# A change to a kernel

A Trainium2 kernel in Tile. Each change is traced through the code before it is run; then its result is given, and at the end why.

## The inputs

From the reference program:

~~~python
D_MODEL = 1024
BATCH = 1
SEQ = 256
DEPTH = 2
GRID_W = 64
CTX_LEN = 256
ATT_HEADS = 8
ATT_KV_HEADS = 2
ATT_HEAD_DIM = 64
ATT_GROUP = ATT_HEADS // ATT_KV_HEADS
WINDOW = 128
ATT_BLOCK = 128
ATT_SPAN = ATT_BLOCK + 2 * WINDOW
ROPE_THETA = 10000.0
ML_HEADS = 4
ML_QK_DIM = 64
ML_V_DIM = 128
ML_CHUNK = 64
ML_CONV = 5
GATE_CAP = 15.0
ATT_WIDTH = ATT_HEADS * ATT_HEAD_DIM
ATT_KV_WIDTH = ATT_KV_HEADS * ATT_HEAD_DIM
ML_QK_WIDTH = ML_HEADS * ML_QK_DIM
ML_WIDTH = ML_HEADS * ML_V_DIM
ML_GATES = 4 * ML_HEADS
MIX_WIDTH = ATT_WIDTH + ML_WIDTH
SPLIT_SIZES = (ATT_WIDTH, ATT_KV_WIDTH, ATT_KV_WIDTH, ML_QK_WIDTH, ML_QK_WIDTH, ML_WIDTH, ML_WIDTH, ML_GATES)
IN_WIDTH = ATT_WIDTH + 2 * ATT_KV_WIDTH + 2 * ML_QK_WIDTH + 2 * ML_WIDTH + ML_GATES
FFN_DIM = 2816
N_EXPERTS = 8
TOP_K = 2
EPS = 1e-6
HEAD_DIM = 64
N_MIX_HEADS = D_MODEL // HEAD_DIM
CONV_WIDTH = D_MODEL // 4
CONV_GROUPS = CONV_WIDTH // HEAD_DIM
RET_HEADS = (N_MIX_HEADS - CONV_GROUPS) // 2
def setup_inputs(seed=0):
    out = dict(first_inputs(seed))
    for name, value in second_inputs(seed + 1).items():
        if name != "x":
            out[name + "_2"] = value
    return out
def setup_inputs(seed=0):
    import zlib
    import numpy as np
    out = dict(_drawn_inputs(seed))
    spreads = {}
    factors = {'norm1_g': 3.488,
     'norm2_g': 3.143,
     'conv_b': 7.092,
     'attn_sink': 8.0,
     'g_att': 5.706,
     'g_ml': 7.583,
     'b_router': 8.0,
     'rel_bias_2': 5.198}
    for name, (base, spread) in spreads.items():
        noise = np.random.default_rng([zlib.crc32(name.encode()), seed]).standard_normal(out[name].shape)
        drawn = base * np.exp(spread * noise) if base else spread * noise
        out[name] = jnp.asarray(drawn.astype(out[name].dtype))
    for name, factor in factors.items():
        out[name] = (out[name] * factor).astype(out[name].dtype)
    return out
~~~

## The kernel

This version passes the check below. Parts that the changes do not touch are left out, as marked.

~~~python
from contextlib import ExitStack, contextmanager
import numpy as np
import concourse.bass as bass
import concourse.tile as tile
from concourse import mybir
from concourse.bass import ds
from concourse._compat import with_exitstack
F32 = mybir.dt.float32
F32R = mybir.dt.float32r
BF = mybir.dt.bfloat16
I32 = mybir.dt.int32
U32 = mybir.dt.uint32
# ... lines 13 to 17 left out
KC = 8
S = 256
T = 512
FF = 2816
NFC = FF // 128
NEG = -1.0e30
ALPHA = (2.0 * 2) ** 0.25
# ... lines 25 to 47 left out
NCB = _o
# ... lines 49 to 56 left out
def constants():
# ... lines 58 to 65 left out
    one = np.ones((128, 128), f)
# ... lines 67 to 72 left out
    P = np.zeros((128, 128), f)
# ... lines 74 to 94 left out
    P = np.zeros((128, 128), f)
    for m in range(128):
        b, d = divmod(m, 64)
        if d < 32:
            P[b * 64 + d + 32, m] = -1
        else:
            P[b * 64 + d - 32, m] = 1
    put2("rot_p", P)
# ... lines 103 to 129 left out
def piece_list(name):
# ... lines 131 to 141 left out
    if name == "ffn_w2":
        return [(k0, n, [(c * 256, 256)]) for k0, n in ((0, 8), (8, 8), (16, 6)) for c in range(4)]
    if name == "exp_w13":
        return [(k0, 4, [(c * 256, 256), (FF + c * 256, 256)]) for c in range(11) for k0 in (0, 4)]
# ... lines 146 to 159 left out
    if name == "w_down_2":
        return [(k0, n, [(c * 256, 256)]) for c in range(4) for k0, n in ((0, 8), (8, 8), (16, 6))]
    raise KeyError(name)
def piece_offsets(name):
    out, o = [], 0
    for k0, n, cols in piece_list(name):
        w = n * sum(c[1] for c in cols)
        out.append((o, n, w // n))
        o += 128 * w
    return out, o
def lay(name, w):
    parts = []
    for k0, n, cols in piece_list(name):
        rows = w[k0 * 128:(k0 + n) * 128].reshape(n, 128, -1)
        p = np.concatenate([rows[:, :, c:c + m] for c, m in cols], 2) if len(cols) > 1 else \
            rows[:, :, cols[0][0]:cols[0][0] + cols[0][1]]
        parts.append(p.transpose(1, 0, 2).reshape(-1))
    return np.concatenate(parts)
@with_exitstack
def tile_kernel(ctx, tc, A, out, dbg=None, stop=None, mark=lambda s: None):
    nc = tc.nc
    V, SC, PE, GP = nc.vector, nc.scalar, nc.tensor, nc.gpsimd
# ... lines 182 to 185 left out
    cst = ctx.enter_context(tc.tile_pool(name="cst", bufs=1))
    ring = ctx.enter_context(tc.tile_pool(name="ring", bufs=1))
    ps = ctx.enter_context(tc.tile_pool(name="ps", bufs=1, space=PSUM))
    dram = ctx.enter_context(tc.tile_pool(name="dr", bufs=1, space=bass.MemoryType.DRAM))
    NB = {"A": 2, "S": 3, "T": 2, "P": 1}
    turn = [0]
    def bank(tag="A"):
        return ps.tile([128, 512], F32, name="bk" + tag, tag=tag, bufs=NB[tag])
    def bank2():
        turn[0] += 1
        return bank("ASS"[turn[0] % 3])
# ... lines 197 to 202 left out
    def C(n, lo=0, hi=None):
# ... lines 204 to 217 left out
    def slot(kind, dt):
        which = 1 if kind == "raw" else 2
        turn = seq[kind] % sum(r[which] for r in rings)
        seq[kind] += 1
        for r in rings:
            if turn < r[which]:
                if r[0] is None:
                    return xT[:, :, S:]
                return r[0].tile([128, 2048 if kind == "raw" else 1024], dt, name=kind, tag=kind, bufs=r[which])
            turn -= r[which]
    def load(name, i, layer=None):
# ... lines 229 to 232 left out
        if name.startswith("exp"):
            if tuple(raw.shape) == (128, 2048):
# ... lines 235 to 243 left out
    ahead, split, expert_at, copied = {}, {}, {}, [None]
    def prefetch(name, i, layer=None):
        ahead[name, i, layer] = load(name, i, layer)
    def piece(name, i, layer=None, room=None):
# ... lines 248 to 252 left out
        for k in range(0, n, g):
# ... lines 254 to 258 left out
            if name.startswith("exp"):
                r = raw[:, k * w // 256:(k * w + m) // 256, :]
                h3, l3 = [t.rearrange("p (a b) -> p a b", b=256) for t in (hi, lo)]
                copied[0] = SC.copy(h3, r)
                V.tensor_sub(l3, r, h3.bitcast(F32))
            else:
                r = raw[:, k * w:k * w + m]
                SC.copy(hi[:, :m], r)
                V.tensor_sub(lo[:, :m], r, hi[:, :m].bitcast(F32))
            for j in range(0, m, w):
                H.append(hi[:, j:j + w])
                L.append(lo[:, j:j + w])
        return H, L
    def whole(name, i, layer):
        return (ahead.pop((name, i, layer), None) or load(name, i, layer))[0]
    def mm3(o, wh, wl, xh, xl, start, stop):
# ... lines 275 to 280 stand in the diff
        return PE.matmul(o, tl, wh, start=False, stop=stop)
    def hilo(hi, lo, src, scale=None):
        SC.copy(hi, src)
        V.tensor_sub(lo, src, hi.bitcast(F32))
    cur = {}
    def t2k(name, dt=F32):
        return cur["w"].tile([128, 512], dt, name=name, tag="t2k", bufs=cur["n2"])
    def t1k(name, dt=F32):
        return cur["w"].tile([128, 256], dt, name=name, tag="t1k", bufs=cur["n1"])
    def big(name, shape=(4, T), dt=F32R):
        return cur["b"].tile([128] + list(shape), dt, name=name, tag="big", bufs=cur["nb"])
    @contextmanager
    def phase(name, nb, n2, n1):
        with tc.tile_pool(name=name, bufs=1, reuse_waits="tile") as p:
# ... lines 295 to 309 left out
    def mod_piece(l, i, prompt=True):
        got = []
        def products():
            p = bank()
            raw, n, w = got
            for k in range(KC):
                j, kc = k % 4, 2 * (k % 4) + k // 4
                PE.matmul(p[32 * j:32 * j + 32, :256], cond[:, kc, :], raw[:, kc * w:(kc + 1) * w],
                          start=k < 4, stop=k >= 4)
            turn_mods()
            g = ring.tile([128, 256], F32, name="modr", tag="modr", bufs=1)
            SC.copy(g, p[:, :256])
            def turn():
# ... lines 323 to 326 left out
                V.tensor_reduce(m, p2.rearrange("p (j g r) -> p j r g", j=2, g=4)[:, :, 0:2, :], axis=AX, op=ALU.add)
                bm = vcol("b_mod", 48 * l + 2 * i, 2)
                V.tensor_add(m, m, bm[:, :, None].to_broadcast([128, 2, 2]))
            turns.append(turn)
            if prompt:
                turn_mods()
        return 1, lambda: got.extend(ahead.pop(("w_mod", i, l), None) or load("w_mod", i, l)), products
# ... lines 334 to 338 left out
    def mod_scale(l, which, g):
# ... lines 340 to 342 left out
        gv = vcol(g, 8 * l, 8)[:, :, None].to_broadcast([128, KC, 2])
        V.scalar_tensor_tensor(a, mod[l][:, j:j + 8, :], 1.0, gv, op0=ALU.add, op1=ALU.mult)
        return a, mod[l][:, j - 8:j, :]
    def rstd_of(o, p, eps):
        t = rows("sq", o.shape[-1])
        a = SC.activation(o, p, AF.Abs_reciprocal_sqrt, bias=small[:, eps:eps + 1])
        V.scalar_tensor_tensor(t, p, EPS[eps], o, op0=ALU.add, op1=ALU.mult)
        V.scalar_tensor_tensor(t, t, -0.5, o, op0=ALU.mult, op1=ALU.mult)
        return a, V.scalar_tensor_tensor(o, t, 1.5, o, op0=ALU.add, op1=ALU.mult)
    def early_table(src):
        SC.activation(small[:, 4:5], src[:, 0:1], AF.Abs_reciprocal_sqrt, bias=small[:, 0:1])
    def rows(name, N):
        return ring.tile([128, 512], F32, name=name, tag=name, bufs=2 if name == "sq" else 1)[:, :N]
    def act_pair():
        out = []
        for nm in ("acth", "actl"):
            t = [big(nm), big(nm)]
            out.append([t[c // 4][:, c % 4, :] for c in range(KC)])
# ... lines 361 to 366 left out
    def adaln(N, a=None, b=None, full=None, idle=False):
        xa, seen, P, acc = [], [], [], []
        def chunk(c):
            if a is not None and not xa:
                xa.extend([full[:, c, :] for c in range(KC)] if full is not None else big8("xa"))
            sq = rows("sq" if seen or idle else "rstd", N)
            SC.activation(sq, xT[:, c, :N], AF.Square, scale=1.0 / 32.0)
            if idle:
                if not seen:
                    P.append(bank("T")[:, :N])
                PE.matmul(P[0], ones, sq, start=not seen, stop=len(seen) == KC - 1)
                return seen.append(c)
            if not seen:
                acc.append(sq)
            elif len(seen) < KC - 1:
                V.tensor_add(acc[0], acc[0], sq)
            seen.append(c)
            if len(seen) == KC - 3:
                early_table(sq)
            if len(seen) == KC - 1:
                P.append(bank("T")[:, :N])
                PE.matmul(P[0], ones, acc[0], start=True, stop=False)
            elif len(seen) == KC:
                PE.matmul(P[0], ones, sq, start=False, stop=True)
            for s, h in halves(N) if a is not None else []:
                SC.activation(xa[c][:, h], xT[:, c, h], AF.Copy, scale=a[:, c, s:s + 1])
        def factor():
            r = rows("rstd", N)
            rstd_of(r, P[0], 0)
            return r
        def rest(then=None):
            r = factor()
            hi, lo = (None, None) if full is not None else act_pair()
            for c in range(KC):
                V.tensor_mul(xa[c][:, :N], xa[c][:, :N], r)
                for s, h in halves(N):
                    if full is not None:
                        SC.activation(xa[c][:, h], xa[c][:, h], AF.Identity, bias=b[:, c, s:s + 1])
                        continue
                    SC.activation(hi[c][:, h], xa[c][:, h], AF.Identity, bias=b[:, c, s:s + 1])
                    V.scalar_tensor_tensor(lo[c][:, h], xa[c][:, h], b[:, c, s:s + 1], hi[c][:, h].bitcast(F32),
                                           op0=ALU.add, op1=ALU.subtract)
                if then:
                    then(c)
            return hi, lo
        return chunk, factor, rest
    def residual(l, c, p, N, j):
        for s in range(N // S):
            V.scalar_tensor_tensor(xT[:, c, s * S:(s + 1) * S], p[:, s * S:(s + 1) * S], mod[l][:, j + c, s:s + 1],
                                   xT[:, c, s * S:(s + 1) * S], op0=ALU.mult, op1=ALU.add)
    def gemm_fm(wh, wl, j, hi, lo, t0, N, p=None, start=True, stop=True, k0=0):
        if p is None:
# ... lines 419 to 424 stand in the diff
    def runner():
        flight = []
        def run(units, jobs):
            flat = []
            for i, jb in enumerate(jobs):
                if i == 0:
                    flat.append((0, jb[1]))
                for k, f in enumerate(jb[2:]):
                    flat.append((jb[0], f))
                    if k == 0 and i + 1 < len(jobs):
                        flat.append((0, jobs[i + 1][1]))
            total = sum(c for c, _ in flat)
            done = 0
            for k, u in enumerate(units):
                flight.append(u)
# ... lines 440 to 447 left out
    def token_mixing(l, last, hi, lo, after):
        NX = S if last else T
        mx = cur["b"]
        if True:
# ... lines 452 to 469 left out
            def tmpm(tag, w=512, bufs=2, dt=F32):
                return mx.tile([128, w], dt, name=tag, tag=tag, bufs=bufs)
# ... lines 472 to 477 left out
            for kc in range(KC):
                for t in range(4):
                    mm3t(pv[t], hi[kc][:, t * 128:(t + 1) * 128], lo[kc][:, t * 128:(t + 1) * 128],
                         w[0][kc], w[1][kc], kc == 0, kc == KC - 1)
            for t in range(4):
                SC.copy(vtok[:, t, :], pv[t][:, :128])
                V.tensor_add(gsm[:, t, :], pv[t][:, 128:144], bg)
                SC.copy(vm[:, t, 0, 0:128], pv[t][:, 144:272])
                SC.copy(vm[:, t, 1, 0:56], pv[t][:, 272:328])
# ... lines 487 to 490 left out
            def gates():
# ... lines 492 to 496 left out
                fl = mx.tile([128, 4, 2, 4], F32, name="fl")
                fd = mx.tile([128, 4, 2, 4], F32, name="fd")
                V.tensor_scalar(IG, t4[:, :, :, 0, :], 15.0, None, op0=ALU.mult)
                V.tensor_scalar(fd, t4[:, :, :, 1, :], 15.0, None, op0=ALU.mult)
                SC.activation(fy, fd, AF.Exp, scale=-1.0)
                V.tensor_scalar(fu, fy, 1.0, None, op0=ALU.add)
                SC.activation(fl, fu, AF.Ln)
                V.tensor_scalar(fd, fu, -1.0, None, op0=ALU.add)
# ... lines 505 to 507 left out
                V.scalar_tensor_tensor(LF, fl, -1.0, fd, op0=ALU.mult, op1=ALU.subtract)
# ... lines 509 to 527 left out
            def conv_chunk(c, p, streams):
# ... lines 529 to 531 left out
                SC.copy(ci[:, n0:n0 + ns, 2:258], p.rearrange("p (s t) -> p s t", t=S))
# ... lines 533 to 535 left out
                for k in range(1, 5):
                    V.scalar_tensor_tensor(y, ci[:, n0:n0 + ns, k:k + 256], w(k), y, op0=ALU.mult, op1=ALU.add)
                th_ = t2k("ct")[:, :ns * S].rearrange("p (s t) -> p s t", t=S)
                SC.activation(th_, y, AF.Tanh, scale=0.5)
                V.scalar_tensor_tensor(qk[:, c, n0:n0 + ns, :], th_, 1.0, y, op0=ALU.add, op1=ALU.mult)
            ssm = mx.tile([128, 4, 4], F32, name="ssm")
            MF, MB = C("MF"), C("MB")
            def mlstm_head(st, h):
# ... lines 544 to 546 left out
                def weights():
# ... lines 548 to 552 left out
                    for d in range(2):
                        B = bp[:, d * 256:(d + 1) * 256]
                        lf = [LF[:, 2 * st + sc, d, h:h + 1].to_broadcast([128, 128]) for sc in range(2)]
# ... lines 556 to 564 left out
                        for sc in range(2):
                            V.scalar_tensor_tensor(E[:, o + sc * 128:o + sc * 128 + 128], B[:, sc * 128:sc * 128 + 128],
                                                   a[sc], m, op0=ALU.add, op1=ALU.add)
# ... lines 568 to 570 left out
                        V.scalar_tensor_tensor(E, sp[:, 128 * d:128 * d + 384], 1.0 / 32.0, E, op0=ALU.mult, op1=ALU.mult)
                        W.append(E)
                    if st == 0:
                        for d in range(2):
# ... lines 575 to 577 left out
                            V.scalar_tensor_tensor(q2[b, :], qT, 1.0 / 32.0, eb[b, :], op0=ALU.mult, op1=ALU.mult)
                            qx.append(q2)
                def sums():
                    for t in range(2):
                        p = bank("T")
                        for d in range(2):
# ... lines 584 to 589 left out
                            if st == 0:
                                ops.append((qx[d][b, t * 128:(t + 1) * 128], CA[b, c, d, :]))
# ... lines 592 to 601 left out
                        V.scalar_tensor_tensor(hh, ov[:, 1, :128], r[:, 1:2], hf, op0=ALU.mult, op1=ALU.add)
# ... lines 603 to 610 left out
            def attend(g, qt, st):
                NK = 512 if st == 0 else 256
                k0 = 0 if st == 0 else 256
# ... lines 614 to 618 left out
                def unit(t, i):
                    hold = {}
                    u = 4 * t + i
                    def scores():
# ... lines 623 to 632 left out
                        P = hold["P"] = t2k("P")
# ... lines 634 to 714 left out
            wh, wl = piece("w_in", 5, l)
# ... lines 716 to 746 left out
            mh, ml = act_pair()
# ... lines 748 to 807 left out
        for i, n in ((0, 2), (2, 1), (3, 1)):
            w = [piece("w_out", i + j, l) for j in range(n)]
            P = [bank2()[:, :NX] for _ in range(2 * n)]
            for k in (4, 0):
                for c in range(2 * n):
                    wh, wl = w[c // 2]
# ... lines 814 to 821 left out
    with phase("main", 10, 5, 3) as main:
        cbm.append(main.tile([128, NCB - NC1], F32, name="cbm"))
# ... lines 824 to 828 left out
        chunk, factor, _ = adaln(T)
# ... lines 830 to 833 left out
        hi, lo = act_pair()
# ... lines 835 to 868 left out
        hi, lo = nxt[2]()
        for k0, n in ((0, 8), (8, 8), (16, 6)):
            G = []
            for i in range(k0 // 2, (k0 + n) // 2):
                w = [piece("ffn_w1", i), piece("ffn_w3", i)]
                if i == 0:
                    P4 = [bank2() for _ in range(4)]
                    for kc in range(KC):
                        for m in range(4):
                            wh, wl = w[m // 2]
# ... lines 879 to 894 left out
            for c in range(4):
                wh, wl = piece("ffn_w2", (0 if k0 == 0 else 4 if k0 == 8 else 8) + c)
# ... lines 897 to 909 left out
        hi, lo = nxt[2]()
# ... lines 911 to 921 left out
    with phase("moe", 0, 3, 0) as mp:
# ... lines 923 to 939 left out
        GP.dma_start(br, bass.AP(tensor=A["b_router"].tensor, offset=A["b_router"].offset, ap=[[1, 8], [1, 1]]))
        for i in range(NPRE):
            prefetch("exp_w13", i, 0)
        pl = bank("S")
# ... lines 944 to 1066 left out
        last, made, hg = [None], [None], [None, None]
# ... lines 1068 to 1075 left out
        def slots(e):
# ... lines 1077 to 1081 left out
            ws = mp.tile([128, 1], F32, name="ws", bufs=3)
# ... lines 1083 to 1086 left out
            OT = mp.tile([128, S], F32R, name="OT", bufs=3)
            SC.copy(OT, p[:, :S])
# ... lines 1089 to 1097 left out
        def many(e):
            GT, yb = [], []
            def up(i):
                p = bank()
                s = mp.tile([128, 256], F32, name="s", bufs=2)
                g = mp.tile([128, 256], F32, name="g", bufs=2)
                for k in range(2):
                    wh, wl = piece("exp_w13", 2 * i + k, e)
                    for kc in range(4):
                        at[0] = mm3t(p, hg[0][:, 0, 4 * k + kc, :], hg[0][:, 1, 4 * k + kc, :], wh[kc], wl[kc],
                                     k == 0 and kc == 0, k == 1 and kc == 3)
# ... lines 1109 to 1115 left out
                gh_ = mp.tile([128, 256], F32R, name="gh", bufs=11)
                gl_ = mp.tile([128, 256], F32R, name="gl", bufs=11)
                hilo(gh_, gl_, pt[:, :256])
                GT.append((gh_, gl_))
            def down(i):
                if i == 0:
                    yb.extend(bank("S") for _ in range(2))
                wh, wl = piece("exp_w2", i, e)
                for c in range(2):
                    gh_, gl_ = GT[i][0][:, c * 128:(c + 1) * 128], GT[i][1][:, c * 128:(c + 1) * 128]
                    for q in range(2):
                        at[0] = mm3t(yb[q], gh_, gl_, wh[c][:, q * 512:(q + 1) * 512], wl[c][:, q * 512:(q + 1) * 512],
                             i == 0 and c == 0, i == 10 and c == 1)
                turned()
            def done(ws, OT):
                yh = mp.tile([128, D], F32R, name="yh")
                yl = mp.tile([128, D], F32R, name="yl")
                for q in range(2):
                    sl, y = slice(q * 512, (q + 1) * 512), yb[q]
                    SC.activation(yh[:, sl], y, AF.Copy, scale=ws)
                    V.scalar_tensor_tensor(yl[:, sl], y, ws, yh[:, sl].bitcast(F32), op0=ALU.mult, op1=ALU.subtract)
                return e, yh, yl, OT
            return up, down, done
        def few(e):
            GT, yb = [], []
            def up(i, ahead_of=None):
                n = min(2, 11 - i)
                p = bank()
                s = mp.tile([128, 256], F32, name="s", bufs=2)
                g = mp.tile([128, 256], F32, name="g", bufs=2)
                for m in range(n):
                    pm_ = p[:, m * 256:(m + 1) * 256]
                    for k in range(2):
                        raw = whole("exp_w13", 2 * (i + m) + k, e)
                        for kc in range(4):
                            for h in range(2):
                                at[0] = PE.matmul(pm_[64 * h:64 * h + 64, :].rearrange("p (m c) -> p m c", m=2),
                                          hg[1][:, (4 * k + kc) * 64:(4 * k + kc + 1) * 64],
                                          raw[:, 2 * kc:2 * kc + 2, h * 128:(h + 1) * 128],
                                          start=k == 0 and kc == 0, stop=k == 1 and kc == 3)
# ... lines 1156 to 1164 left out
                gw = mp.tile([128, 256], F32, name="gw", bufs=6)
                GT.extend(gw[:, m * 128:(m + 1) * 128] for m in range(n))
                def turn():
# ... lines 1168 to 1170 left out
                    SC.copy(gw[:, :n * 128], pt[:, :n * 128])
                later.append(turn)
                if e == 7 and i == 10:
                    early_table(s)
            def down(i):
                if i == 0:
                    yb.append(bank("S"))
# ... lines 1178 to 1194 left out
        for pr in range(4):
# ... lines 1196 to 1229 left out
            if pr < 3:
                number(ea + 2)
                with tc.issue_after(split_now("exp_w13", 0, ea + 2).ins):
                    back.append(B_[2](*sb))
            else:
                back.append(B_[2](*sb))
# ... lines 1236 to 1239 left out
    dump("x4", xT)
    if stop == "moe":
        return
    mark("b2.pre")
    b2 = ctx.enter_context(tc.tile_pool(name="b2", bufs=1))
    cb2 = b2.tile([128, NCB2], F32, name="cb2")
    GP.dma_start(cb2, A["consts2"])
    bias = b2.tile([128, 6, 384], F32, name="bias")
    cur.update(b=b2, w=b2, nb=4, n2=6, n1=NT1)
    def C2(n):
# ... lines 1250 to 1258 stand in the diff
    for c in range(KC):
        V.scalar_tensor_tensor(X[c], X[c], vcol("final_g", c), r, op0=ALU.mult, op1=ALU.mult)
        hilo(hi[c], lo[c], X[c])
    dump("xsb", xT)
    def position_bias():
        rbt = b2.tile([33, 6], F32, name="rbt")
        V.memset(rbt, NEG)
        GP.dma_start(rbt[0:32, :], A["rel_bias_2"])
        hk = b2.tile([128, 6, 256], F32, name="hk")
        def rows_of():
            p = bank("T")
            PE.matmul(p[0:6, :384], rbt, C2("buck")[0:33, :], start=True, stop=True)
            u = b2.tile([6, 384], F32, name="u")
            V.tensor_copy(u, p[0:6, :384])
            ud = dram.tile([6, 384], F32, name="ud")
            nc.sync.dma_start(ud, u)
            nc.sync.dma_start(hk, bass.AP(tensor=ud.tensor, offset=ud.offset, ap=[[1, 128], [384, 6], [1, 256]]))
        def spread(h):
            p = bank("T")
            PE.matmul(p[:, :256], C2("anti"), hk[:, h, :], start=True, stop=True)
            V.tensor_copy(bias[:, h, 128:384], p[:, :256])
            SC.copy(bias[:, h, 0:128], p[:, 128:256])
        return rows_of, spread
    def layernorm(l, which, final=False):
        g, b = f"ln{which}_g_2", f"ln{which}_b_2"
        sh = b2.tile([128, S], F32, name="lnsh")
        s12 = b2.tile([128, 2 * S], F32, name="lns")
        pp = []
        def squares(c):
            SC.activation(xT[:, c, S:], X[c], AF.Square, scale=1.0 / 32.0)
        def chunk(c, p):
            if c < 2:
                V.scalar_tensor_tensor(X[c], X[c], ALPHA, p, op0=ALU.mult, op1=ALU.add)
                if c == 1:
                    V.tensor_add(s12[:, :S], X[0], X[1])
                return
            if c == 2:
                ps_ = bank("T")
                PE.matmul(ps_[:, :S], ones, s12[:, :S], start=True, stop=True)
                SC.activation(sh, ps_[:, :S], AF.Copy, scale=1.0 / 256.0)
                for k in (2, 3, 0, 1, 4, 5, 6, 7):
                    if k < 2:
                        V.tensor_sub(X[k], X[k], sh)
                        squares(k)
                    else:
                        V.scalar_tensor_tensor(X[k], X[k], ALPHA, sh, op0=ALU.mult, op1=ALU.subtract)
                    if k == 2:
                        V.tensor_add(X[c], X[c], p)
                V.tensor_add(s12, xT[:, 0, :], xT[:, 1, :])
            else:
                V.tensor_add(X[c], X[c], p)
            squares(c)
            if c < KC - 2:
                V.tensor_add(s12, s12, xT[:, c, :])
                if c == 4:
                    early_table(s12)
                return
            if c == KC - 2:
                pp.append(bank("T"))
                PE.matmul(pp[0], ones, s12, start=True, stop=False)
            PE.matmul(pp[0][:, :S], ones, X[c], start=False, stop=False)
            PE.matmul(pp[0][:, S:2 * S], ones, xT[:, c, S:], start=False, stop=c == KC - 1)
        def rest():
            hi, lo = (None, None) if final else pair8()
            mu, r = t1k("mu"), t1k("rstd")
            m2, v = t1k("m2"), t1k("var")
            SC.activation(m2, pp[0][:, :S], AF.Square, scale=1.0 / D)
            V.tensor_scalar(mu, pp[0][:, :S], 1.0 / D, None, op0=ALU.mult)
            V.tensor_sub(v, pp[0][:, S:2 * S], m2)
            for c in range(NZ):
                V.tensor_sub(X[c], X[c], mu)
            anchor[:] = rstd_of(r, v, 1)
            with tc.issue_after(anchor[1].ins):
                for c in range(KC):
                    if c >= NZ:
                        V.tensor_sub(X[c], X[c], mu)
                    z = xT[:, c, S:]
                    V.tensor_mul(z, X[c], r)
# ... lines 1337 to 1339 left out
                    if (final and c % 2) or (not final and c < 2):
                        V.tensor_scalar(X[c], z, gc, bc, op0=ALU.mult, op1=ALU.add)
                    else:
                        SC.activation(X[c], z, AF.Identity, scale=gc, bias=bc)
                    if not final:
                        V.tensor_sub(lo[c], X[c], hi[c].bitcast(F32))
# ... lines 1346 to 1349 left out
    def mixer(l, hi, lo, after):
        with tc.tile_pool(name=f"hm{l}", bufs=1, reuse_waits="tile") as mx:
# ... lines 1352 to 1354 left out
            def tok(P2, t3, w, k, t):
                for kc in k:
                    mm3t(P2[t], hi[kc][:, t * 128:(t + 1) * 128], lo[kc][:, t * 128:(t + 1) * 128],
                         w[0][kc], w[1][kc], kc == 0, kc == KC - 1)
                if kc == KC - 1:
                    SC.copy(t3[:, t, :], P2[t])
            def tile3(name, shape=(3, S)):
                return mx.tile([128] + list(shape), F32, name=name)
# ... lines 1363 to 1367 left out
            mh, ml = pair8()
# ... lines 1369 to 1372 left out
            def gemm(f):
                P = []
                def step(w, j):
                    if j == 0:
                        P.append(bank())
                    p = gemm_fm(*w, j, hi, lo, 0, S, P[0][:, j * S:(j + 1) * S])
# ... lines 1379 to 1381 left out
            def job(i, f, n=2):
                w = []
                st = gemm(f)
                return [1, lambda: w.extend(pieces(i))] + [lambda j=j: st(w, j) for j in range(n)]
            def rotated(dst):
                def f(j, p):
                    t, k = dst[j]
                    s = t1k("rs")
                    SC.copy(s, p)
# ... lines 1391 to 1397 left out
                    pend.append(turn)
# ... lines 1399 to 1404 left out
            def silu2(k0):
                def f(j, p):
                    SC.activation(rg[:, k0 + j, :], p, AF.Tanh, scale=0.5)
                    V.scalar_tensor_tensor(rg[:, k0 + j, :], rg[:, k0 + j, :], 1.0, p, op0=ALU.add, op1=ALU.mult)
                return f
            def conv_c(j, p):
                SC.copy(cc[:, j, :], p)
            def conv_h(j, p):
# ... lines 1413 to 1415 left out
                for k in (1, 2):
                    V.scalar_tensor_tensor(cy[:, j, :], cx[:, j, k:k + S], w(k), cy[:, j, :], op0=ALU.mult, op1=ALU.add)
            def conv_b(j, p):
                V.tensor_mul(cy[:, j, :], cy[:, j, :], p)
                hilo(mh[6 + j], ml[6 + j], cy[:, j, :])
            dec = C2("decay").rearrange("p (h t) -> p h t", h=6)
            po = [None]
            def pair_bank(h):
                if h % 2 == 0:
                    po[0] = bank("P")
# ... lines 1426 to 1431 left out
            def retention(h):
                c, b = h // 2, slice(64 * (h % 2), 64 * (h % 2) + 64)
                W = []
                def scores():
# ... lines 1436 to 1438 left out
                    W.append(t2k("W"))
                    V.tensor_mul(W[0][:, :256], sp[:, :256], dec[:, h, :])
                    V.tensor_mul(W[0][:, 256:384], sp[:, 256:384], dec[:, h, 0:128])
                def sums():
# ... lines 1443 to 1448 left out
                    st = mx.tile([128, 2, 4], F32, name="st", bufs=2)
                    V.tensor_reduce(st[:, 0, :], pg, axis=AX, op=ALU.add)
                    V.tensor_scalar(st[:, 0, :], st[:, 0, :], 1.0 / 64.0, None, op0=ALU.mult)
                    V.tensor_sub(y, pg, st[:, 0, :][:, :, None].to_broadcast([128, 4, 64]))
                    sq = t1k("rsq")
                    SC.activation(sq, y.rearrange("p g e -> p (g e)"), AF.Square, scale=0.125)
                    V.tensor_reduce(st[:, 1, :], sq.rearrange("p (g e) -> p g e", g=4), axis=AX, op=ALU.add)
                    SC.activation(st[:, 1, :], st[:, 1, :], AF.Sqrt, bias=small[:, 3:4], scale=4.0)
                    V.reciprocal(st[:, 1, :], st[:, 1, :])
                    V.tensor_mul(yt[:, :, 128 * c:128 * c + 128].rearrange("p t (h e) -> p t h e", h=2),
                                 y.rearrange("p (t h) e -> p t h e", t=2),
                                 st[:, 1, :].rearrange("p (t h) -> p t h", t=2)[:, :, :, None].to_broadcast([128, 2, 2, 64]))
                return scores, None, sums
            def moba(h):
                c, b = h // 2, slice(64 * (h % 2), 64 * (h % 2) + 64)
                hold = {}
                def scores():
# ... lines 1466 to 1470 left out
                    m = mx.tile([128, 2], F32, name="mm", bufs=4)
                    for t, (c0, c1) in enumerate(((0, 128), (128, 384))):
                        V.tensor_reduce(m[:, t:t + 1], z[:, c0:c1], axis=AX, op=ALU.max)
                    V.tensor_scalar(m, m, -1.0, None, op0=ALU.mult)
                    P = hold["P"] = t2k("P")
                    if h % 2 == 0:
                        den[0] = mx.tile([128, 2, 2], F32, name="dn", bufs=3)
                    hold["den"] = den[0]
                    for t, (c0, c1) in enumerate(((0, 128), (128, 384))):
                        SC.activation(P[:, c0:c1], z[:, c0:c1], AF.Exp, bias=m[:, t:t + 1],
                                      accum_out=den[0][:, t, h % 2:h % 2 + 1])
                def turned():
                    pt = bank("T")
                    for k in range(3):
                        PE.transpose(pt[:, k * 128:(k + 1) * 128], hold["P"][:, k * 128:(k + 1) * 128], ident)
                    PT = hold["PT"] = t2k("PT")
                    SC.copy(PT[:, :384], pt[:, :384])
                def sums():
# ... lines 1489 to 1494 left out
                    V.tensor_mul(ym[:, :, 128 * c:128 * c + 128].rearrange("p t (h e) -> p t h e", h=2),
                                 p[:, :256].rearrange("p (t h e) -> p t h e", t=2, h=2),
                                 dn[:, :, :, None].to_broadcast([128, 2, 2, 64]))
                return scores, turned, sums
            den = [None]
            def turn(y, c):
# ... lines 1501 to 1503 left out
                if y is yt:
                    V.tensor_mul(rg[:, c, :], rg[:, c, :], p[:, :S])
                    hilo(mh[c], ml[c], rg[:, c, :])
                else:
                    hilo(mh[3 + c], ml[3 + c], p[:, :S])
            run = runner()
            w = pieces(0, 1)
            P2 = [bank2()[:, :384] for _ in range(2)]
            for kc in range(KC):
                for t in range(2):
                    tok(P2, rv, w, (kc,), t)
# ... lines 1515 to 1520 left out
            def tok_step(k, t):
                if not PV:
                    PV.extend(bank()[:, :384] for _ in range(2))
                tok(PV, mv, w2, k, t)
                flush()
            jt = [1.5, lambda: w2.extend(pieces(2, 3))] + [lambda t=t: tok_step(range(KC), t) for t in range(2)]
            jm = [job(7 + i, plain((((qm, 0), (qm, 1)), ((qm, 2), (km, 0)), ((km, 1), (km, 2)))[i])) for i in range(3)]
            mark(f"b2.{l}.ret")
            none = (None,) * 3
            units = [(None, None, pb[0]) if l == 0 else none] + [retention(h) for h in range(6)]
            if l == 0:
                units += [(None, None, lambda h=h: (pb[1](h), pb[1](h + 1))) for h in (0, 2, 4)]
            run(units, [job(6, qk[2]), jt] + jm)
            mark(f"b2.{l}.moba")
            T = lambda y, c: (None, None, lambda: turn(y, c))
            M = [moba(h) for h in range(6)]
            units = M[:3] + [T(yt, 0)] + M[3:4] + [T(yt, 1)] + M[4:5] + [T(ym, 0), T(yt, 2), T(ym, 1)] + M[5:] + [none] * 2
            run(units, [job(10, silu2(0)), job(11, silu2(2), 1), job(12, conv_c), job(13, conv_h), job(14, conv_b)])
            mark(f"b2.{l}.w_out")
            for i, n in ((0, 2), (2, 1), (3, 1)):
                w = [piece("w_out_2", i + j, l) for j in range(n)]
                P = [bank2()[:, :S] for _ in range(2 * n)]
                for k0, k1 in ((0, 4), (6, 8), (4, 6)) if i == 0 else ((0, 4), (4, 8)):
                    for c in range(2 * n):
                        wh, wl = w[c // 2]
                        last = k0 == 4
                        gemm_fm(wh[k0:k1], wl[k0:k1], c % 2, mh, ml, 0, S, P[c], k0 == 0, last, k0)
                        if last:
                            after(2 * i + c, P[c])
                    if i == 0 and k0 == 0:
                        turn(ym, 2)
    def conv_ffn(l, hi, lo, after):
        with tc.tile_pool(name=f"cf{l}", bufs=1, reuse_waits="tile") as fp:
            ca = [fp.tile([128, 2, S + 2], F32, name=f"ca{i}") for i in range(2)]
            for t in ca:
                V.memset(t[:, :, 0:2], 0.0)
            F = []
            fh8, fl8 = pair8()
            for i in range(11):
                w = [piece("w_up_2", 2 * i, l)]
                if i == 0:
                    with tc.issue_after(anchor[0].ins), tc.issue_after(anchor[1].ins):
                        w.append(piece("w_up_2", 1, l))
                    P = [bank2()[:, :S] for _ in range(4)]
                    for k0 in range(0, KC, KG):
                        for m in (0, 1, 2, 3):
                            wh, wl = w[m // 2]
                            for kc in range(k0, k0 + KG):
                                gemm_fm(wh[kc:kc + 1], wl[kc:kc + 1], m % 2, hi, lo, 0, S, P[m], kc == 0, kc == KC - 1, kc)
                else:
                    p = bank()
                    P = [p[:, :S], p[:, S:]]
                    for j in range(2):
                        gemm_fm(*w[0], j, hi, lo, 0, S, P[j])
                a = ca[i % 2]
                if i:
                    SC.copy(a[:, :, 2:], p.rearrange("p (j t) -> p j t", j=2))
                for j in range(0 if i else 2):
                    SC.copy(a[:, j, 2:], P[j])
                y = t2k("fy")
                for j in range(2):
                    w_ = lambda k: vcol("ffn_conv_w_2", 66 * l + 22 * k + 2 * i + j)
                    yj = y[:, j * S:(j + 1) * S]
                    V.tensor_scalar(yj, a[:, j, 0:S], w_(0), None, op0=ALU.mult)
                    for k in (1, 2):
                        V.scalar_tensor_tensor(yj, a[:, j, k:k + S], w_(k), yj, op0=ALU.mult, op1=ALU.add)
                SC.activation(y, y, AF.Gelu)
                if i:
                    w.append(piece("w_up_2", 2 * i + 1, l))
                    p = bank()
                    for j in range(2):
                        gemm_fm(*w[1], j, hi, lo, 0, S, p[:, j * S:(j + 1) * S])
                    V.tensor_mul(y, y, p)
# ... lines 1594 to 1607 stand in the diff
                    wh, wl = piece("w_down_2", 3 * c + q, l)
                    n = len(wh)
# ... lines 1610 to 1617 stand in the diff
    pb = position_bias()
    for l in range(2):
        mark(f"b2.{l}.w_in")
        n1 = layernorm(l, 1)
        mixer(l, hi, lo, n1[0])
        mark(f"b2.{l}.ln1")
        hi, lo = n1[1]()
        dump(f"ln1{l}", xT)
        mark(f"b2.{l}.ffn")
        n2 = layernorm(l, 2, l == 1)
        conv_ffn(l, hi, lo, n2[0])
        mark(f"b2.{l}.ln2")
        hi, lo = n2[1]()
        dump(f"ln2{l}", xT)
def overflow(tc, mp, bank, slot, A, ev, rank, sel8, cmb, cap, htk, given, C, ident):
    nc = tc.nc
    V, SC, PE = nc.vector, nc.scalar, nc.tensor
    e1 = ds(ev, 1)
    def tile_of(tag, shape, bufs=1):
        return mp.tile([128] + list(shape), F32, name="o" + tag, tag=tag, bufs=bufs)
# ... lines 1638 to 1645 left out
    for t in range(2):
        V.tensor_scalar(O[:, t, :], C("iota"), col[:, t, 0:1], col[:, t, 1:2], op0=ALU.is_equal, op1=ALU.mult)
# ... lines 1648 to 1674 left out
    g8 = [slot("hl", F32) for _ in range(2)]
    gT = [g8[k // 4][:, (k % 4) * 256:(k % 4 + 1) * 256] for k in range(8)] + [tile_of("g", (256,), 2) for _ in range(2)] + \
        [O4[:, 2:4, :].rearrange("p a b -> p (a b)")]
    for i in range(11):
        pp = bank()
        for k in range(2):
            w = load("exp_w13", 2 * i + k)
            for kc in range(4):
                PE.matmul(pp, hg[:, 4 * k + kc, :], w[:, kc, :], start=k == 0 and kc == 0, stop=k == 1 and kc == 3)
# ... lines 1684 to 1707 left out
def arrays_of(inputs):
    f = {k: np.asarray(v) for k, v in inputs.items()}
    a = {}
    a["vecs"] = np.ascontiguousarray(np.concatenate([f[n].reshape(-1, 128) for n, _ in VEC_ROWS], 0).T)
# ... lines 1712 to 1724 left out
def kernel(**inputs):
# ... lines 1726 to 1730 left out
    for n in _IN:
        arrays[f"in_{n}_dram"] = a[n]
        aps[n] = nc.dram_tensor(f"in_{n}_dram", a[n].shape, mybir.dt.from_np(a[n].dtype), kind="ExternalInput").ap()
# ... lines 1734 to 1739 left out
~~~

## The check

Each version is built for the chip and then run in the instruction-level simulator with its race detector on. The run must end, and the outputs must be finite and agree with the reference within bounds. A version can fail by a data race, a semaphore race, a deadlock, NaN or inf, wrong values, a read of memory that it has not written, or a refusal by the build. The simulator fills memory that was never written with NaN and refuses most reads of bytes that still belong to an earlier tile. Tile gives a tile its slot at its first write; tiles of one tag take their slots in the order in which the code first writes them, while other ready work may be reordered; a deadlock over slots is found when the kernel is built.

## Change 1, to the kernel above

~~~diff
--- before.py
+++ after.py
@@ -275,6 +275,14 @@
         PE.matmul(o, wh, xh, start=start, stop=False)
         PE.matmul(o, wh, xl, start=False, stop=False)
         PE.matmul(o, wl, xh, start=False, stop=stop)
+    class Pair(list):
+        def __init__(self, t):
+            super().__init__(t[:, c, 0, :] for c in range(t.shape[1]))
+            self.lo = [t[:, c, 1, :] for c in range(t.shape[1])]
+            self.both = [t[:, c].rearrange("p v t -> p (v t)") for c in range(t.shape[1])]
+    def mm3b(o, wh, wl, x, k, start, stop):
+        PE.matmul(o, wl, x[k], start=start, stop=False)
+        PE.matmul(o[:, None, :].to_broadcast([128, 2, S]), wh, x.both[k], start=False, stop=stop)
     def mm3t(o, th, tl, wh, wl, start, stop):
         PE.matmul(o, th, wh, start=start, stop=False)
         PE.matmul(o, th, wl, start=False, stop=False)
@@ -419,6 +427,10 @@
             p = bank()[:, :N]
         n = len(wh)
         for kc in range(n):
+            if isinstance(hi, Pair):
+                mm3b(p, wh[kc][:, j * 128:(j + 1) * 128], wl[kc][:, j * 128:(j + 1) * 128], hi, k0 + kc,
+                     start and kc == 0, stop and kc == n - 1)
+                continue
             mm3(p, wh[kc][:, j * 128:(j + 1) * 128], wl[kc][:, j * 128:(j + 1) * 128],
                 hi[k0 + kc][:, t0:t0 + N], lo[k0 + kc][:, t0:t0 + N], start and kc == 0, stop and kc == n - 1)
         return p
@@ -1250,9 +1262,8 @@
         o, w = CBLOB2[n]
         return cb2[:, o:o + w]
     def pair8():
-        hi = b2.tile([128, KC, S], F32R, name="ph", tag="ph", bufs=2)
-        lo = b2.tile([128, KC, S], F32R, name="pl", tag="pl", bufs=2)
-        return [hi[:, c, :] for c in range(KC)], [lo[:, c, :] for c in range(KC)]
+        p = Pair(b2.tile([128, KC, 2, S], F32R, name="ph", tag="ph", bufs=2))
+        return p, p.lo
     X = [xT[:, c, :S] for c in range(KC)]
     hi, lo = pair8()
     r = nxt[1]()
@@ -1594,14 +1605,14 @@
                 for j in range(0 if i else 2):
                     V.tensor_mul(y[:, j * S:(j + 1) * S], y[:, j * S:(j + 1) * S], P[2 + j])
                 if i < 4:
-                    fh, fl = fh8[2 * i:2 * i + 2], fl8[2 * i:2 * i + 2]
                     for j in range(2):
-                        hilo(fh[j], fl[j], y[:, j * S:(j + 1) * S])
+                        hilo(fh8[2 * i + j], fl8[2 * i + j], y[:, j * S:(j + 1) * S])
+                        F.append((fh8, 2 * i + j))
                 else:
-                    fh, fl = [fp.tile([128, 2, S], F32R, name=n, bufs=7) for n in ("fh", "fl")]
-                    hilo(fh.rearrange("p j t -> p (j t)"), fl.rearrange("p j t -> p (j t)"), y)
-                    fh, fl = [[t[:, j, :] for j in range(2)] for t in (fh, fl)]
-                F.append((fh, fl))
+                    t = fp.tile([128, 2, 2, S], F32R, name="fh", bufs=7)
+                    hilo(t[:, :, 0, :], t[:, :, 1, :], y.rearrange("p (j t) -> p j t", j=2))
+                    t = Pair(t)
+                    F.extend((t, j) for j in range(2))
             for c in range(4):
                 P2 = [bank2()[:, :S] for _ in range(2)]
                 for q in range(3):
@@ -1610,8 +1621,8 @@
                     for j in range(2):
                         for kc in range(n):
                             k = 8 * q + kc
-                            mm3(P2[j], wh[kc][:, j * 128:(j + 1) * 128], wl[kc][:, j * 128:(j + 1) * 128],
-                                F[k // 2][0][k % 2], F[k // 2][1][k % 2], k == 0, k == NFC - 1)
+                            mm3b(P2[j], wh[kc][:, j * 128:(j + 1) * 128], wl[kc][:, j * 128:(j + 1) * 128],
+                                 *F[k], k == 0, k == NFC - 1)
                         if q == 2:
                             after(2 * c + j, P2[j])
     anchor = []
~~~

### Trace

1. Hunks in order.
 - (a) `Pair` and `mm3b` are added. `Pair` holds hi views (a list), lo views and `both` views of a [128, n, 2, 256] tile. `mm3b` replaces three matmuls by two, and the second has a step-0 PSUM output.
 - (b) `gemm_fm` branches on `isinstance(hi, Pair)`.
 - (c) `pair8` takes one "ph" tile [128, 8, 2, 256], bufs 2, instead of "ph" and "pl".
 - (d) In `conv_ffn`, `F` becomes a flat list of (Pair, index), and "fh" becomes [128, 2, 2, 256], bufs 7, replacing "fh" and "fl".
 - (e) The w_down loop calls `mm3b(..., *F[k], ...)`.

2. Space. Old `ph` and `pl` each took 8·256·4 = 8192 bytes, times 2 bufs, times 2 tags = 32768. New `ph` takes 8·2·256·4 = 16384, times 2 = 32768. Old fh and fl took 2048·7·2 = 28672; the new tile takes 4096·7 = 28672. Growth is zero.

3. Indices of `Pair`. For `pair8`, `t.shape[1]` is 8, so `x[c]` is `t[:, c, 0, :]`, `lo[c]` is `t[:, c, 1, :]`, and `both[c]` joins v and t. In a row, v steps 256 and t steps 1 with count 256, so (v t) is a contiguous run of 512: hi in columns 0..255, lo in 256..511. For "fh", `t.shape[1]` is 2. Name `S` is the module's 256, and no printed line in the kernel rebinds it; `T` is rebound only inside `mixer`.

4. Who writes the bytes before the first read? The initial pair is written by `hilo(hi[c], lo[c], X[c])`. In layernorm, `SC.activation(X[c], z, ...)` is followed by `V.tensor_sub(lo[c], X[c], hi[c].bitcast(F32))`; the write of `hi[c]` falls in left-out lines 1337 to 1339, whose names are unchanged. Mixer chunks 6 and 7 come from `conv_b`, 0..2 and 3..5 from `turn`. In the old code `mm3` read hi and lo of the same chunk too, so `both` reads nothing that had no earlier reader.

5. In `mixer`, is chunk 5 read before `turn(ym, 2)`? For i = 0 the ranges are (0,4), (6,8), (4,6), and `turn(ym, 2)` is traced after the first. The branch passes `k0 + kc`, hence 0..3, 6, 7, 4, 5. `both[5]` is read only in the last range. Closed.

6. `F`, by hand. At i = 0, `F` gets (fh8, 0) and (fh8, 1); at i = 3, (fh8, 6) and (fh8, 7), filling all eight chunks. At i = 4, a new tile gives entries 8 and 9; at i = 10, entries 20 and 21. That is 22 = NFC, and seven "fh" tiles meet bufs 7, so no slot is reused. In w_down q = 0 gives k 0..7 and q = 2 with n = 6 gives 16..21. Start is at k = 0 and stop at k = 21. `*F[k]` supplies x and k in the parameter order of `mm3b`.

7. The write `hilo(t[:, :, 0, :], t[:, :, 1, :], y.rearrange("p (j t) -> p j t", j=2))`: each operand is [128, 2, 256], the destinations step 512 in j, the source 256. `hi.bitcast(F32)` keeps the element size; `h3.bitcast(F32)` already applies it to a three-dimensional view. No PSUM input is added.

8. Slots of "ph". The order is initial pair, mixer's `mh`, the pair after ln1, `fh8`, the pair after ln2. Third: its first write needs the initial pair free, whose readers are the input jobs, all before w_out; layernorm's `rest` follows w_out. Fourth waits for `mh`, read last in w_out. Fifth waits for the ln1 pair, read last in the w_up gemms. Hi and lo formerly had their last readers in the same matmul groups, so joining them delays no release past a write it depends on. No cycle forms.

9. Other users. `tok` slices `hi[kc][:, t * 128:...]`, which works on list items. `gemm_fm(*w, j, hi, lo, 0, S, ...)` always has t0 = 0 and N = S in this part, so dropping t0 and N is harmless. In the earlier phases hi is a plain list from `act_pair`, and the branch is not taken. In `gemm_fm(wh[kc:kc + 1], ..., kc == 0, kc == KC - 1, kc)` n is 1, so start and stop fall on chunks 0 and 7.

10. Arithmetic of `mm3b`. The first matmul gives wl·xh, the second wh·xh and wh·xl into the same columns. All three terms of `mm3` are present. Does the step-0 output accumulate rather than keep the last pass? The output walks columns 0..255, then 0..255 again. The first matmul, with `start` at the first chunk, sets the bits on those 256 columns. The Trainium skill's PSUM page states that without `first_mm` an element is added where the bit is set; each streamed column is then one addition, the two hits on one column 256 columns apart. Putting the `wl` product first means the broadcast matmul never carries start, so no overwrite happens in it. The skill's warning about naming an element twice is for a DMA destination, not a matmul; it does not say how a matmul with a repeated output address behaves. A model that gathers all old values before scattering would lose wh·xh and give grossly wrong values. That stays the open risk.

11. Legality of that operand. The moving operand is 512 columns, the limit the tensor engine page gives. The output covers 1 KiB inside one bank. Dim 0 is still the partitions, and the later dims step 0 and 1. The output is [128, 2, 256] against rhs [128, 512]: counts agree while shapes differ. `few` passes a three-dimensional output with a three-dimensional rhs, so the printed code does not settle whether only counts matter.

12. Banks. In `gemm`, `P[0][:, j*S:(j+1)*S]` puts two groups in one bank; start of j = 1 clears the bits of j = 0, whose group has finished. The same applies to `p` in `conv_ffn`, and each half stays in its own columns under the broadcast. Readers of PSUM still follow the stop matmul of the same tile.

13. Weighing: space, indices, slots and first writes all close. The riskiest access is the step-0 output, supported by element-wise accumulation with bits set by the preceding `PE.matmul(o, wl, x[k], start=start, stop=False)`. If it fails, wrong values come first, with a build refusal over shape as the lesser possibility. The forecast is a pass.

Verdict before the run: it passes the check (chance of passing: 66 in 100).

### Result

The version was refused by the build.

~~~text
AssertionError: Matmult output 0 (bkA_13592): the access pattern [[512, 128], [0, 2], [1, 256]] ([step, count] pairs, steps in elements) names some elements more than once. No semaphore wait can go between two writes of one instruction, and bass does not define which of them stays (an accumulating DMA loses additions). Name each element once, or split the instruction into several, each waiting for the one before to complete.
  line 1396, in <lambda>: return [1, lambda: w.extend(pieces(i))] + [lambda j=j: st(w, j) for j in range(n)]
  line 1389, in step: p = gemm_fm(*w, j, hi, lo, 0, S, P[0][:, j * S:(j + 1) * S])
  line 431, in gemm_fm: mm3b(p, wh[kc][:, j * 128:(j + 1) * 128], wl[kc][:, j * 128:(j + 1) * 128], hi, k0 + kc,
  line 285, in mm3b: PE.matmul(o[:, None, :].to_broadcast([128, 2, S]), wh, x.both[k], start=False, stop=stop)
~~~

## Why change 1 failed

Another version passed the same check. Against the failing version:

~~~diff
--- before.py
+++ after.py
@@ -281,8 +281,13 @@
             self.lo = [t[:, c, 1, :] for c in range(t.shape[1])]
             self.both = [t[:, c].rearrange("p v t -> p (v t)") for c in range(t.shape[1])]
     def mm3b(o, wh, wl, x, k, start, stop):
-        PE.matmul(o, wl, x[k], start=start, stop=False)
-        PE.matmul(o[:, None, :].to_broadcast([128, 2, S]), wh, x.both[k], start=False, stop=stop)
+        PE.matmul(o, wh, x.both[k], start=start, stop=False)
+        PE.matmul(o[:, :S], wl, x[k], start=False, stop=stop)
+    def gemm_b(w, j, x, p, k0=0, start=True, stop=True):
+        n = len(w[0])
+        for kc in range(n):
+            mm3b(p, w[0][kc][:, j * 128:(j + 1) * 128], w[1][kc][:, j * 128:(j + 1) * 128], x, k0 + kc,
+                 start and kc == 0, stop and kc == n - 1)
     def mm3t(o, th, tl, wh, wl, start, stop):
         PE.matmul(o, th, wh, start=start, stop=False)
         PE.matmul(o, th, wl, start=False, stop=False)
@@ -427,10 +432,6 @@
             p = bank()[:, :N]
         n = len(wh)
         for kc in range(n):
-            if isinstance(hi, Pair):
-                mm3b(p, wh[kc][:, j * 128:(j + 1) * 128], wl[kc][:, j * 128:(j + 1) * 128], hi, k0 + kc,
-                     start and kc == 0, stop and kc == n - 1)
-                continue
             mm3(p, wh[kc][:, j * 128:(j + 1) * 128], wl[kc][:, j * 128:(j + 1) * 128],
                 hi[k0 + kc][:, t0:t0 + N], lo[k0 + kc][:, t0:t0 + N], start and kc == 0, stop and kc == n - 1)
         return p
@@ -1295,11 +1296,15 @@
         sh = b2.tile([128, S], F32, name="lnsh")
         s12 = b2.tile([128, 2 * S], F32, name="lns")
         pp = []
+        def added(c, p):
+            for v in range(2):
+                V.tensor_add(X[c], X[c], p[:, v * S:(v + 1) * S])
         def squares(c):
             SC.activation(xT[:, c, S:], X[c], AF.Square, scale=1.0 / 32.0)
         def chunk(c, p):
             if c < 2:
-                V.scalar_tensor_tensor(X[c], X[c], ALPHA, p, op0=ALU.mult, op1=ALU.add)
+                V.scalar_tensor_tensor(X[c], X[c], ALPHA, p[:, :S], op0=ALU.mult, op1=ALU.add)
+                V.tensor_add(X[c], X[c], p[:, S:])
                 if c == 1:
                     V.tensor_add(s12[:, :S], X[0], X[1])
                 return
@@ -1314,10 +1319,10 @@
                     else:
                         V.scalar_tensor_tensor(X[k], X[k], ALPHA, sh, op0=ALU.mult, op1=ALU.subtract)
                     if k == 2:
-                        V.tensor_add(X[c], X[c], p)
+                        added(c, p)
                 V.tensor_add(s12, xT[:, 0, :], xT[:, 1, :])
             else:
-                V.tensor_add(X[c], X[c], p)
+                added(c, p)
             squares(c)
             if c < KC - 2:
                 V.tensor_add(s12, s12, xT[:, c, :])
@@ -1550,12 +1555,12 @@
             mark(f"b2.{l}.w_out")
             for i, n in ((0, 2), (2, 1), (3, 1)):
                 w = [piece("w_out_2", i + j, l) for j in range(n)]
-                P = [bank2()[:, :S] for _ in range(2 * n)]
+                P = [bank2() for _ in range(2 * n)]
                 for k0, k1 in ((0, 4), (6, 8), (4, 6)) if i == 0 else ((0, 4), (4, 8)):
                     for c in range(2 * n):
                         wh, wl = w[c // 2]
                         last = k0 == 4
-                        gemm_fm(wh[k0:k1], wl[k0:k1], c % 2, mh, ml, 0, S, P[c], k0 == 0, last, k0)
+                        gemm_b((wh[k0:k1], wl[k0:k1]), c % 2, mh, P[c], k0, k0 == 0, last)
                         if last:
                             after(2 * i + c, P[c])
                     if i == 0 and k0 == 0:
@@ -1579,13 +1584,13 @@
                             for kc in range(k0, k0 + KG):
                                 gemm_fm(wh[kc:kc + 1], wl[kc:kc + 1], m % 2, hi, lo, 0, S, P[m], kc == 0, kc == KC - 1, kc)
                 else:
-                    p = bank()
-                    P = [p[:, :S], p[:, S:]]
+                    P = [bank2() for _ in range(2)]
                     for j in range(2):
-                        gemm_fm(*w[0], j, hi, lo, 0, S, P[j])
+                        gemm_b(w[0], j, hi, P[j])
                 a = ca[i % 2]
-                if i:
-                    SC.copy(a[:, :, 2:], p.rearrange("p (j t) -> p j t", j=2))
+                for j in range(2 if i else 0):
+                    SC.copy(a[:, j, 2:], P[j][:, S:])
+                    V.tensor_add(a[:, j, 2:], a[:, j, 2:], P[j][:, :S])
                 for j in range(0 if i else 2):
                     SC.copy(a[:, j, 2:], P[j])
                 y = t2k("fy")
@@ -1614,7 +1619,7 @@
                     t = Pair(t)
                     F.extend((t, j) for j in range(2))
             for c in range(4):
-                P2 = [bank2()[:, :S] for _ in range(2)]
+                P2 = [bank2() for _ in range(2)]
                 for q in range(3):
                     wh, wl = piece("w_down_2", 3 * c + q, l)
                     n = len(wh)
~~~

`mm3b` hands the tensor engine an output view, `o[:, None, :].to_broadcast([128, 2, S])`, whose middle step is 0. The message prints it as `[[512, 128], [0, 2], [1, 256]]`: per partition 2·256 = 512 elements are named, but only 256 are distinct, each named twice. The deciding rule comes from the message: one instruction must name each output element once, because no semaphore wait can go between its two writes and the builder leaves undefined which stays. The assertion fires while `gemm` emits its `gemm_fm` call in a mixer job, so no program results.

The repair's `PE.matmul(o, wh, x.both[k], start=start, stop=False)` writes 512 distinct columns of a bank: wh·xh in the lower half, wh·xl in the upper. `PE.matmul(o[:, :S], wl, x[k], start=False, stop=stop)` adds wl·xh to the lower half only. Callers now take a full `bank2()` and sum the halves: through `added`, through the `V.scalar_tensor_tensor` and `V.tensor_add` in `chunk` for c < 2, or through the copy and `V.tensor_add` into `a`. The `isinstance(hi, Pair)` branch goes, so calls that remain on `gemm_fm` use `mm3` again. This is a cure: the three products survive and no output repeats.

The kernel before the change issued three `mm3` matmuls into plain, unrepeated outputs.

The trace in hindsight. Step 10 went wrong. It asked whether the step-0 output accumulates and answered from the has_written rule, that each streamed column "is then one addition". That rule is stated for a matmul without `first_mm` onto an element; the step stretched it to two visits within one instruction. It also set aside the DMA warning about naming an element twice. Its reason, that no wait can go between two writes of one DMA, is the reason the message gives for one instruction.

Step 11, on legality, asked only about the 512-column limit, bank size, the dimensions' steps and matching counts, never whether the pattern's elements are distinct. `to_broadcast` in an output position showed the repetition before the run. Step 13 ranked a refusal, and over shape, below wrong values; both the order and the reason were off.

The counts in steps 2, 6 and 11 hold on recounting.

To carry over. When a change puts a broadcast or any step-0 dimension on the output of a matmul, count named against distinct elements: this builder refuses an output that names an element twice, whatever PSUM accumulation might do with it.
